# A change to a kernel

A Trainium2 kernel in Tile. Each change is traced through the code before it is run; then its result is given, and at the end why.

## The inputs

From the reference program:

~~~python
D_MODEL = 1024
BATCH = 1
SEQ = 256
DEPTH = 2
MLSTM_HEADS = 4
MLSTM_HEAD_DIM = D_MODEL // MLSTM_HEADS
MLSTM_WIDTH = MLSTM_HEADS * MLSTM_HEAD_DIM
MLSTM_CHUNK = 64
QK_CONV_WIDTH = 4
CONV_WIDTH = D_MODEL
SHORT_CONV_K = 3
D_FF = 3584
N_EXPERTS = 8
TOP_K = 2
N_DENSE = (DEPTH + 1) // 2
N_MOE = DEPTH // 2
ALPHA = (2 * DEPTH) ** 0.25
BETA = (8 * DEPTH) ** -0.25
LN_EPS = 1e-5
SPLIT_SIZES = (2 * MLSTM_WIDTH, MLSTM_WIDTH, MLSTM_WIDTH, MLSTM_HEADS, MLSTM_HEADS,
               CONV_WIDTH, CONV_WIDTH, CONV_WIDTH, D_MODEL, D_MODEL)
PROJ_WIDTH = sum(SPLIT_SIZES)
kernel_name = 'hybrid_mlstm_shortconv_moe_deepnorm'
_drawn_inputs = setup_inputs
def setup_inputs(seed: int = 0) -> dict:
    key = jax.random.key(seed)
    ks = jax.random.split(key, 20)
    f32 = jnp.float32
    nrm = lambda k, shape, scale: jax.random.normal(k, shape, f32) * scale
    D, H, W, Wc = D_MODEL, MLSTM_HEADS, MLSTM_WIDTH, CONV_WIDTH
    b_gates = jnp.concatenate(
        [nrm(ks[5], (DEPTH, H), 0.1),
         jnp.linspace(3.0, 6.0, H, dtype=f32)[None, :] + nrm(ks[6], (DEPTH, H), 0.1)], axis=-1)
    return {
        'x': nrm(ks[0], (BATCH, SEQ, D), 1.0),
        'c': nrm(ks[1], (BATCH, D), 1.0),
        'w_ada': nrm(ks[2], (DEPTH, D, 6 * D), 0.5 * D ** -0.5),
        'b_ada': nrm(ks[3], (DEPTH, 6 * D), 0.02),
        'w_in': nrm(ks[4], (DEPTH, D, PROJ_WIDTH), D ** -0.5),
        'b_gates': b_gates,
        'conv_qk': nrm(ks[7], (DEPTH, QK_CONV_WIDTH, 2 * W), QK_CONV_WIDTH ** -0.5),
        'hn_gain': 1.0 + nrm(ks[8], (DEPTH, W), 0.05),
        'conv_short': nrm(ks[9], (DEPTH, SHORT_CONV_K, Wc), SHORT_CONV_K ** -0.5),
        'w_out': nrm(ks[10], (DEPTH, D, D), BETA * D ** -0.5),
        'ln_g': 1.0 + nrm(ks[11], (DEPTH, 2, D), 0.05),
        'ln_b': nrm(ks[12], (DEPTH, 2, D), 0.02),
        'dense_w13': nrm(ks[13], (N_DENSE, D, 2 * D_FF), D ** -0.5),
        'dense_w2': nrm(ks[14], (N_DENSE, D_FF, D), BETA * D_FF ** -0.5),
        'w_router': nrm(ks[15], (N_MOE, D, N_EXPERTS), D ** -0.5),
        'moe_w13': nrm(ks[16], (N_MOE, N_EXPERTS, D, 2 * D_FF), D ** -0.5),
        'moe_w2': nrm(ks[17], (N_MOE, N_EXPERTS, D_FF, D), BETA * D_FF ** -0.5),
    }
def setup_inputs(seed=0):
    import zlib
    import numpy as np
    out = dict(_drawn_inputs(seed))
    spreads = {}
    factors = {'hn_gain': 3.098}
    for name, (base, spread) in spreads.items():
        noise = np.random.default_rng([zlib.crc32(name.encode()), seed]).standard_normal(out[name].shape)
        drawn = base * np.exp(spread * noise) if base else spread * noise
        out[name] = __import__('jax').numpy.asarray(drawn.astype(out[name].dtype))
    for name, factor in factors.items():
        out[name] = (out[name] * factor).astype(out[name].dtype)
    return out
~~~

## The kernel

This version passes the check below. Parts that the changes do not touch are left out, as marked.

~~~python
from collections import deque
from contextlib import ExitStack
import concourse.bass as bass
import concourse.tile as tile
from concourse import mybir
from concourse._compat import with_exitstack
from concourse.masks import make_identity
F32 = mybir.dt.float32
F32R = mybir.dt.float32r
BF = mybir.dt.bfloat16
I32 = mybir.dt.int32
AF = mybir.ActivationFunctionType
OP = mybir.AluOpType
AX = mybir.AxisListType
IN_ORDER = {mybir.EngineType.DVE, mybir.EngineType.Activation}
D = 1024
S = 256
H = 4
DH = 256
FF = 3584
NE = 8
KC = D // 128
STEPS = FF // 512
# ... lines 24 to 26 left out
NRAW = 4
NHI = 7
AHEAD = 4
LEAD = 1
NR = NE - 1
C_QK, C_V, C_O, C_IG, C_FG = 0, 2048, 3072, 4096, 4100
C_CB, C_CC, C_CX, C_GA, C_GB = 4104, 5128, 6152, 7176, 8200
SH_A, SC_A, G_A, SH_F, SC_F, G_F = range(6)
# ... lines 35 to 37 left out
def trunk(ctx: ExitStack, tc: tile.TileContext, x, c, w_ada, b_ada, w_in, w_gates, b_gates, conv_qk,
          hn_gain, conv_short, w_out, ln_g, ln_b, dense_w13, dense_w2, w_router, moe_w13,
          moe_w2, out):
    nc = tc.nc
    V, A, T, G = nc.vector, nc.scalar, nc.tensor, nc.gpsimd
    const = ctx.enter_context(tc.tile_pool(name="const", bufs=1))
    wts = ctx.enter_context(tc.tile_pool(name="wts", bufs=1))
    big = ctx.enter_context(tc.tile_pool(name="big", bufs=6))
    half = ctx.enter_context(tc.tile_pool(name="half", bufs=5))
    rows = ctx.enter_context(tc.tile_pool(name="rows", bufs=1))
    small = ctx.enter_context(tc.tile_pool(name="small", bufs=2))
    before_moe = ctx.enter_context(ExitStack())
    dense = before_moe.enter_context(tc.tile_pool(name="dense", bufs=1))
    psum = ctx.enter_context(tc.tile_pool(name="psum", bufs=8, space=bass.MemoryType.PSUM))
    def bank(shape=(128, 512), name="bank"):
        return psum.tile(list(shape), F32, tag="bank", name=name)
    def t8(name, dt=F32):
        return big.tile([128, KC, S], dt, tag="t8", name=name)
    def tok8(name, dt=F32):
        return big.tile([128, 2, D], dt, tag="t8", name=name)
    def h4(name, dt=F32, shape=(128, 4, S)):
        return half.tile(list(shape), dt, tag="h4", name=name)
    def bcast(src, n):
        return bass.AP(tensor=src.tensor, offset=src.offset, ap=[[0, 128], [1, n]])
    def split(hi, lo, src):
        A.copy(hi, src)
        V.tensor_tensor(lo, src, hi.bitcast(F32), op=OP.subtract)
    turns = {}
    def turn(name, n, dt, size):
        if name not in turns:
            turns[name] = [0, [wts.tile([128, size], dt, name=f"{name}{i}") for i in range(n)]]
        t = turns[name]
# ... lines 70 to 76 stand in the diff
    def convert(raw, later=False):
        a = raw.shape[1]
        hi = turn("hi", NHI, F32R, 1024).rearrange("p (a b) -> p a b", a=a)
        lo = turn("lo", NHI, F32R, 1024).rearrange("p (a b) -> p a b", a=a)
        A.copy(hi, raw)
        if not later:
            V.tensor_tensor(lo, raw, hi.bitcast(F32), op=OP.subtract)
        return (hi, lo, raw) if later else (hi, lo)
    def halves(raw):
# ... lines 86 to 104 stand in the diff
        for q, old in zip((plan, loaded, made), st[0]):
            q.clear()
            q.extend(old)
        for k, n in st[1].items():
            turns[k][0] = n
    lead = [0]
    def unit():
        for _ in range(2):
            convert_ahead(1)
            yield made.popleft()
# ... lines 115 to 124 stand in the diff
        return w.rearrange("(c p) n -> p c n", p=128)
    ident = const.tile([128, 128], F32, name="ident")
    make_identity(nc, ident)
    both = const.tile([128, 64], F32, name="both")
    V.tensor_tensor(both, ident[:, 0:64], ident[:, 64:128], op=OP.add)
    ones = const.tile([128, 128], F32, name="ones")
    V.memset(ones, 1.0)
    neghalf = const.tile([128, 1], F32, name="neghalf")
    V.memset(neghalf, -0.5)
    cT = const.tile([128, 8], F32, name="cT")
    nc.scalar.dma_start(cT, c[0].rearrange("(p j) -> p j", j=8))
    cond = const.tile([128, 8], F32, name="cond")
    A.activation(cond, cT, AF.Silu)
    z = tok8("z_in")
    nc.scalar.dma_start(z, x[0].rearrange("(t p) d -> p t d", p=128))
    def rows_to_cols(t, n, srcs):
        r = small.tile([128, 512], F32, tag="hf", bufs=2, name="prow")[0:n, 0:128]
        for d, src in srcs:
            nc.scalar.dma_start(r[d], src)
        pt = bank()
        T.transpose(pt[:, 0:n], r, ident[0:n, 0:n])
        A.copy(t, pt[:, 0:n])
    badaT = const.tile([128, 96], F32, name="badaT")
    rows_to_cols(badaT, 96, [(slice(0, 96), b_ada.rearrange("l (s p) -> (l s) p", p=128))])
    prm = [const.tile([128, 128], F32, name=f"prm{l}") for l in range(2)]
    bg = const.tile([64, 2], F32, name="bg")
    def params():
        V.memset(bg, 0.0)
        for l in range(2):
            rows_to_cols(prm[l], 128, [
                (slice(0, 64), conv_qk[l].rearrange("t (c p) -> (t c) p", p=128)),
                (slice(64, 88), conv_short[l].rearrange("t (c p) -> (t c) p", p=128)),
                (slice(88, 96), hn_gain[l].rearrange("(c p) -> c p", p=128)),
                (slice(96, 128), (ln_g, ln_b)[l].rearrange("l i (c p) -> (l i c) p", p=128))])
# ... lines 159 to 165 left out
    wr = const.tile([128, KC, NE], F32, name="wr")
    wada = [units_of(w_ada[l]) for l in range(2)]
# ... lines 168 to 171 left out
    def ada_acc(l, s, hf, accs=None):
        c0 = s * D + hf * 512
        acc = accs or [dense.tile([128, 512], F32, tag=f"acc{i}", bufs=2 - i, name=f"acc{i}") for i in range(2)]
        for jh in range(2):
            raw = load((wada[l][:, (s * 2 + hf) * 2 + jh, :], 4))
            for jj in range(4):
                j, a = jh * 4 + jj, acc[jj % 2]
                if j < 2:
                    behind(V.tensor_scalar(a, raw[:, jj], cond[:, j:j + 1], None, op0=OP.mult))
                else:
                    V.scalar_tensor_tensor(a, raw[:, jj], cond[:, j:j + 1], a, op0=OP.mult, op1=OP.add)
        if accs is None:
            V.tensor_tensor(acc[0], acc[0], acc[1], op=OP.add)
            return acc[0:1]
        return accs
    def ada_col(l, s, dst, plus, hf, accs=None):
        acc = ada_acc(l, s, hf, accs)
        def then():
            pt = bank((128, 4, 128))
            for cc in range(4):
                for i, a in enumerate(acc):
                    T.matmul(pt[:, cc, :], a[:, cc * 128:cc * 128 + 128], ones, start=i == 0, stop=i == len(acc) - 1)
            b0 = l * 48 + s * 8 + hf * 4
            V.scalar_tensor_tensor(dst[:, hf * 4:hf * 4 + 4], pt[:, :, 0], plus, badaT[:, b0:b0 + 4],
                                   op0=OP.add, op1=OP.add)
        return then
    def ada_row(l, s, dst, hf):
        c0 = s * D + hf * 512
        d = dst[:, hf * 512:hf * 512 + 512]
        nc.sync.dma_start(d, bcast(b_ada[l, c0:c0 + 512], 512))
        acc, = ada_acc(l, s, hf)
        def then():
            pt = bank()
            T.matmul(pt, ones, acc, start=True, stop=True)
            V.scalar_tensor_tensor(d, pt, 1.0, d, op0=OP.add, op1=OP.add)
        return then
    tasks, second = [], []
    def background(more=True):
        while second:
            second.pop(0)()
        if more and tasks:
            second.append(tasks.pop(0)())
# ... lines 214 to 216 left out
    def col_tasks(l, s, plus):
        dst = small.tile([128, 8], F32, tag="adac", bufs=4, name="adac")
        tasks.extend([lambda hf=hf: ada_col(l, s, dst, plus, hf) for hf in range(2)])
        return dst
    def row_tasks(l, s):
        dst = (rows if s == G_F else dense).tile([128, D], F32, tag="g1", name="g1")
        tasks.extend([lambda hf=hf: ada_row(l, s, dst, hf) for hf in range(2)])
        return dst
    def rsqrt_eps(dst, var):
        t = small.tile([128, 1], F32, tag="ve", bufs=4, name="ve")
        V.tensor_scalar(t, var, EPS, None, op0=OP.add)
        G.tensor_tensor(dst, t, neghalf, op=OP.pow)
    def stats(st, r, hf):
        V.bn_stats(st[:, hf, :], r[:, hf])
    def mean_rstd(st):
        mv = small.tile([128, 2], F32, tag="mv", name="mv")
# ... lines 233 to 236 left out
    class Norm:
        def __init__(self, tb, y, xA, g1):
            self.tb, self.y, self.xA, self.g1 = tb, y, xA, g1
            self.r = h4("r", F32, (128, 2, 512))
            self.st = small.tile([128, 2, 6], F32, tag="st", name="st")
# ... lines 242 to 263 left out
        for tb in range(2):
# ... lines 265 to 271 left out
        V.tensor_tensor(Gc, g, sc1, op=OP.mult)
        V.tensor_tensor(Bc, b, sc1, op=OP.mult)
        V.tensor_tensor(Bc, Bc, sh, op=OP.add)
        return Gc, Bc
    def affine_tile(n, m):
        return small.tile([128, 512], F32, tag="hf", bufs=2, name="hf").rearrange("p (a b) -> p a b", a=n)[:, :, 0:m]
# ... lines 278 to 282 left out
    def z_turned(tb, z, q):
        pt = bank((128, 4, 128))
        for cc in range(4):
            ch = q * 4 + cc
            T.transpose(pt[:, cc], z[:, tb, ch * 128:ch * 128 + 128], ident)
        return pt
    def h_parts(tb, q, pt, Gc, Bc, hi, lo, on_act):
        t = affine_tile(4, 128)
        for cc in range(4):
            ch = q * 4 + cc
# ... lines 293 to 328 left out
        for k2, (whi, wlo) in enumerate(unit()):
# ... lines 330 to 338 left out
    def group(hi, lo):
        out_ = group_banks()
        for kh in range(2):
# ... lines 342 to 344 left out
        T.matmul(o, ahi, whi, start=start, stop=False)
        T.matmul(o, alo, whi, start=False, stop=False)
        T.matmul(o, ahi, wlo, start=False, stop=stop)
    def proj_units(y, parts, k0, ahi, alo, start, stop):
        for tb in range(2):
# ... lines 350 to 356 left out
    def gates(mix, l, hi, lo):
# ... lines 358 to 365 left out
        for src, dst in ((slice(4, 8), slice(0, 4)), (slice(0, 4), slice(32, 36))):
# ... lines 367 to 379 left out
        A.activation(e, e, AF.Ln, bias=1.0)
        V.scalar_tensor_tensor(f, f, 0.0, e, op0=OP.min, op1=OP.subtract)
        V.tensor_tensor_scan(bb, ones[0:4, 0:1].to_broadcast([4, S]), f, 0.0, op0=OP.mult, op1=OP.add)
        V.tensor_tensor(r, r, bb, op=OP.subtract)
        V.tensor_tensor_scan(M, r, r, 0.0, op0=OP.max, op1=OP.max)
        V.tensor_tensor(e, bb, M, op=OP.add)
# ... lines 386 to 388 left out
        def then():
            pc = bank((128, 2, 36))
# ... lines 391 to 394 left out
    def qk_conv(mix, cpads, l, gi, banks, dst):
        for b in range(2):
            cp = cpads[(gi * 2 + b) % 2]
            A.copy(cp[:, :, 3:3 + S], banks[b])
            for m in range(2):
                ch = gi * 4 + b * 2 + m
# ... lines 401 to 406 left out
    def head_scores(mix, h, q, k, M, gcol):
# ... lines 408 to 412 left out
        A.activation(W, W, AF.Exp, scale=-1.0)
# ... lines 414 to 416 left out
        ps = bank()
# ... lines 418 to 426 left out
        for tb in range(2):
# ... lines 428 to 451 left out
        pt = bank((128, 2, S))
        for tb in range(2):
# ... lines 454 to 457 left out
    def mixer(ctx, l, z, norms, Gc, Bc, xA, g1):
# ... lines 459 to 531 left out
        for h2 in range(2):
# ... lines 533 to 540 left out
            for i in range(2):
                up = upads[0]
                V.tensor_tensor(up[:, :, 2:2 + S], b[i], cc[:, 2 * i:2 * i + 2], op=OP.mult)
                for m in range(2):
                    ch = 64 + h2 * 4 + i * 2 + m
# ... lines 546 to 570 left out
            for i in range(2):
                A.activation(sa[:, 2 * i:2 * i + 2], b[i], AF.Sigmoid)
                for m in range(2):
                    ch = i * 2 + m
# ... lines 575 to 594 left out
    def ffn(norms, gb, Gc, Bc, l, g1):
# ... lines 596 to 638 left out
        prev = (0, *up_tokens())
        xA = residual(z, *gb)
        for j in range(1, STEPS):
# ... lines 642 to 654 left out
            prev = (j, ghi, glo)
# ... lines 656 to 660 left out
    def moe(ctx, norms, gb, Gc, Bc, l, g1):
# ... lines 662 to 664 left out
        def h_out(tb, q, pt, on_act):
            for cc in range(4):
                ch = q * 4 + cc
# ... lines 668 to 682 left out
        const = ctx.enter_context(tc.tile_pool(name="mconst", bufs=1))
        small = ctx.enter_context(tc.tile_pool(name="msmall", bufs=2))
        xgs = ctx.enter_context(tc.tile_pool(name="xgs", bufs=1))
        iota8 = const.tile([128, 2, NE], F32, name="iota8")
        G.iota(iota8, pattern=[[0, 2], [1, NE]], base=0, channel_multiplier=0, allow_small_or_imprecise_dtypes=True)
        slots = [const.tile([128, 128], F32, name=f"slots{i}") for i in range(3)]
# ... lines 689 to 693 left out
        before = const.tile([128, 128], BF, name="before")
        V.memset(before, 1.0)
        G.affine_select(before, before, pattern=[[1, 128]], compare_op=OP.is_gt, fill=0.0, base=0,
                        channel_multiplier=-1)
# ... lines 698 to 714 left out
        pt = bank((128, 2, NE))
        for tb in range(2):
            T.transpose(pt[:, tb], lgT[:, tb * 128:tb * 128 + 128], ident[0:NE, 0:NE])
# ... lines 718 to 722 left out
        for i in range(2):
            V.tensor_reduce(m[i], lg, axis=AX.X, op=OP.max)
            V.tensor_tensor(eq, lg, m[i].to_broadcast([128, 2, NE]), op=OP.is_equal)
            V.scalar_tensor_tensor(eq, eq, -float(NE), iota8, op0=OP.mult, op1=OP.add)
            V.tensor_reduce(ix, eq, axis=AX.X, op=OP.min)
            V.tensor_tensor(oh[i], eq, ix.to_broadcast([128, 2, NE]), op=OP.is_equal)
            if i == 0:
                V.scalar_tensor_tensor(lg, oh[0], -3.0e38, lg, op0=OP.mult, op1=OP.add)
        mask = r8("mask", dt=BF)
        V.tensor_tensor(mask, oh[0], oh[1], op=OP.add)
        pp = bank((128, 3, NE))
        for o, parts in ((2, ((ones_b, 0), (ones_b, 1))), (0, ((before, 0),)), (1, ((ones_b, 0), (before, 1)))):
            for i, (w, tb) in enumerate(parts):
                T.matmul(pp[:, o], w, mask[:, tb], start=i == 0, stop=i == len(parts) - 1)
        pos = r8("pos")
        V.scalar_tensor_tensor(pos, mask, -OFF, pp[:, 0:2], op0=OP.mult, op1=OP.add)
        gate = r8("gate")
        pos_r, gate_r = r8("pos_r", NR), r8("gate_r", NR)
        pos_x, gate_x = r8("pos_x", 1), r8("gate_x", 1)
# ... lines 742 to 746 left out
        def order():
            key = const.tile([128, NR], F32, name="key")
            V.scalar_tensor_tensor(key, cnt[:, 0:NR], float(NE), iota8[:, 0, 0:NR], op0=OP.mult, op1=OP.subtract)
            above = const.tile([128, NR, NR], F32, name="above")
            V.tensor_tensor(above, key[:, None, :].to_broadcast([128, NR, NR]),
                            key[:, :, None].to_broadcast([128, NR, NR]), op=OP.is_gt)
            rank = const.tile([128, NR], F32, name="rank")
            V.tensor_reduce(rank, above, axis=AX.X, op=OP.add)
            sel_r = const.tile([128, NR, NR], F32, name="sel_r")
            V.tensor_tensor(sel_r, rank[:, None, :].to_broadcast([128, NR, NR]),
                            iota8[:, 0, 0:NR][:, :, None].to_broadcast([128, NR, NR]), op=OP.is_equal)
            def ranked(src, dst):
                t = small.tile([128, NR, NR], F32, tag="rk", name="rk")
                V.tensor_tensor(t, sel_r, src[:, None, 0:NR].to_broadcast([128, NR, NR]), op=OP.mult)
                V.tensor_reduce(dst, t, axis=AX.X, op=OP.add)
            eid = const.tile([128, NR], F32, name="eid")
            ranked(iota8[:, 0], eid)
            V.tensor_copy(ints[:, 0:NR], eid)
            cs = const.tile([128, NR], F32, name="cs")
            ranked(cnt, cs)
            over = const.tile([128, 3], F32, name="over")
            V.tensor_scalar(over[:, 0:1], cnt[:, NR:NE], 128.0, None, op0=OP.is_gt)
# ... lines 769 to 775 left out
            V.tensor_scalar(light, heavy, -1.0, 1.0, op0=OP.mult, op1=OP.add)
            few = const.tile([128, 2], F32, name="few")
            for i, n in enumerate((5, 3)):
                V.tensor_scalar(few[:, i:i + 1], cs[:, NR - n:NR - n + 1], 64.0, None, op0=OP.is_gt)
            V.scalar_tensor_tensor(few[:, 0:1], few[:, 0:1], heavy, few[:, 1:2], op0=OP.mult, op1=OP.add)
            V.scalar_tensor_tensor(few[:, 0:1], light, 3.0, few[:, 0:1], op0=OP.mult, op1=OP.add)
            V.scalar_tensor_tensor(most, most, 5.0, few[:, 0:1], op0=OP.mult, op1=OP.add)
            V.tensor_copy(ints[:, NR:NE], most)
# ... lines 784 to 786 left out
            for dst, src, o0, o6 in ((pos_x, pos_r, -128.0, -64.0), (gate_x, gate_r, 0.0, 0.0)):
                V.tensor_scalar(dst, col(src, 0), o0, heavy, op0=OP.add, op1=OP.mult)
                t = small.tile([128, 2, 1], F32, tag="px", name="px")
                V.tensor_scalar(t, col(src, NR - 1), o6, light, op0=OP.add, op1=OP.mult)
                V.tensor_tensor(dst, dst, t, op=OP.add)
        bits, sets = deque(), {}
        def xset(odd):
            odd %= 2
            if odd not in sets:
                lo_pool, tag = ((big, "t8"), (xgs, "xg"))[odd]
                sets[odd] = (big.tile([128, 2 * D], F32R, tag="t8", name="x_hi"),
                             lo_pool.tile([128, 2 * D], F32R, tag=tag, name="x_lo"))
            return sets[odd]
        def narrow(pieces):
            return pieces[0][2] is slots[2]
        def places(blocks, dt):
            Dm = small.tile([128, 2, len(blocks), 128], dt, tag="Dm", bufs=1, name="Dm")
            for tb in range(2):
                for i, pieces in enumerate(blocks):
                    w = 64 if narrow(pieces) else 128
                    for c, (pc, gc, slot) in enumerate(pieces):
                        V.tensor_scalar(Dm[:, tb, i, c * w:c * w + w], slot[:, 0:w], pc[:, tb], None, op0=OP.is_equal)
            return [Dm[:, tb].rearrange("p n s -> p (n s)") for tb in range(2)]
        def xviews(odd, n):
            return [t.rearrange("p (k n s) -> p k n s", k=KC, s=128)[:, :, 0:n] for t in xset(odd)]
        def gather_z(block, odd):
            Dm, (hi, lo) = places([[block]], F32), xviews(odd, 1)
            for c2 in range(KC // 2):
                t = affine_tile(2, 128)
                cs = slice(2 * c2, 2 * c2 + 2)
                for i2 in range(2):
                    ch = 2 * c2 + i2
                    pt = bank((128, 128))
                    for tb in range(2):
                        T.matmul(pt, z[:, tb, ch * 128:ch * 128 + 128], Dm[tb], start=tb == 0, stop=tb == 1)
# ... lines 822 to 852 stand in the diff
            return out_
        def back(block):
            pc, gc, slot = block
            pt = bank()
            for tb in range(2):
                t = small.tile([128, 128], F32, tag="Gt", name="Gt")
                V.tensor_scalar(t, slot, pc[:, tb], gc[:, tb], op0=OP.is_equal, op1=OP.mult)
                T.transpose(pt[:, tb * 128:tb * 128 + 128], t, ident)
            gs = small.tile([128, 1], F32, tag="gs", bufs=4, name="gs")
            V.tensor_reduce(gs, pt[:, 0:S], axis=AX.X, op=OP.add)
            DT = small.tile([128, S], F32, tag="DT", bufs=3, name="DT")
            V.tensor_scalar(DT, pt[:, 0:S], 0.0, None, op0=OP.is_gt)
            return gs, DT
        def block_passes(o, hi, lo, whi, wlo, start, stop):
            if lo is None:
                T.matmul(o, hi, whi, start=start, stop=False)
                T.matmul(o, hi, wlo, start=False, stop=stop)
            else:
                passes(o, hi, lo, whi, wlo, start, stop)
        def up(j, xs):
            s = [small.tile([128, 512], F32, tag="ms", bufs=4, name="ms") for _ in xs]
            for c0 in (j * 512, FF + j * 512):
                parts = two_units() if len(xs) > 1 else (hl for _ in range(2) for hl in unit())
                for i, (hi, lo, bl) in enumerate(xs):
                    src, dst = bank(), s[i]
                    for k2, (whi, wlo) in enumerate(parts):
                        for kk in range(2):
                            k = k2 * 2 + kk
                            block_passes(src, hi[:, k], None if lo is None else lo[:, k], whi[:, kk], wlo[:, kk],
                                         k == 0, k == KC - 1)
                    if c0 == FF + j * 512:
                        V.tensor_tensor(dst, src, dst, op=OP.mult)
                    elif lo is None:
                        t = small.tile([128, 512], F32, tag="ms", bufs=4, name="mt")[0:64]
                        A.copy(t, src[64:128])
                        V.tensor_tensor(t, src[0:64], t, op=OP.add)
                        for n in range(2):
                            A.activation(dst[n * 64:n * 64 + 64], t, AF.Silu)
                    else:
                        A.activation(dst, src, AF.Silu)
            return s
        def turned(xs, s):
            out_ = []
            for i, (hi, lo, bl) in enumerate(xs):
                n = 64 if lo is None else 128
                pt = bank((128, 4, n))
                for cc in range(4):
                    sc = s[i][:, cc * 128:cc * 128 + 128]
                    if lo is None:
                        T.matmul(pt[:, cc], sc, both, start=True, stop=True)
                    else:
                        T.transpose(pt[:, cc], sc, ident)
                ghi = small.tile([128, 4, 128], F32R, tag="mg_hi", bufs=3, name="mg_hi")
                if lo is None:
                    split(ghi[:, :, 0:64], ghi[:, :, 64:128], pt)
                    out_.append((ghi, None))
                else:
                    glo = small.tile([128, 4, 128], F32R, tag="mg_lo", bufs=2, name="mg_lo")
# ... lines 911 to 916 stand in the diff
                    for y, (ghi, glo) in zip(ys, gs_):
                        cc = 2 * u + kk
                        for hf_ in range(2):
                            hs = slice(hf_ * 512, hf_ * 512 + 512)
                            block_passes(y[hf_], ghi[:, cc], None if glo is None else glo[:, cc], whi[:, 0, hs],
                                         wlo[:, 0, hs], j == 0 and cc == 0, j == STEPS - 1 and cc == 3)
                    if bits:
                        bits.popleft()()
        def combine(y, gs, DT):
            ys = h4("ys", F32, (128, 2, 512))
            for hf_ in range(2):
                V.scalar_tensor_tensor(ys[:, hf_], y[hf_], gs, g1[:, hf_ * 512:hf_ * 512 + 512], op0=OP.mult,
                                       op1=OP.mult)
            def add(tb, hf_):
                if True:
                    po = bank()
                    T.matmul(po, DT[:, tb * 128:tb * 128 + 128], ys[:, hf_], start=True, stop=True)
                    a = acc[:, tb, hf_ * 512:hf_ * 512 + 512]
                    V.tensor_tensor(a, po, a, op=OP.add)
            bits.extend([lambda tb=tb, hf_=hf_: add(tb, hf_) for tb in range(2) for hf_ in range(2)])
        def bits_left(n):
            while len(bits) > n:
                bits.popleft()()
        def last_norm():
            raw = turn("raw", NRAW, F32, 2048)
            g, b = raw[:, 0:D], raw[:, D:2 * D]
            nc.sync.dma_start(g, bcast(ln_g[l, 1], D))
            nc.sync.dma_start(b, bcast(ln_b[l, 1], D))
            for tb in range(2):
                st = small.tile([128, 2, 6], F32, tag="fst", name="fst")
                r = acc[:, tb].rearrange("p (a b) -> p a b", a=2)
                for hf_ in range(2):
                    stats(st, r, hf_)
                mv, rstd = mean_rstd(st)
                for hf_ in range(2):
                    hs = slice(hf_ * 512, hf_ * 512 + 512)
                    o = acc[:, tb, hs]
                    V.scalar_tensor_tensor(o, o, mv[:, 0:1], g[:, hs], op0=OP.subtract, op1=OP.mult)
                    V.scalar_tensor_tensor(o, o, rstd, b[:, hs], op0=OP.mult, op1=OP.add)
                    nc.sync.dma_start(out[0].rearrange("(t p) d -> p t d", p=128)[:, tb, hs], o)
        def dyn(w, e):
# ... lines 958 to 966 stand in the diff
            if j == STEPS - 1:
                for y, b_ in zip(ex.ys, ex.bk):
                    bits_left(4)
                    combine(y, *b_)
# ... lines 971 to 981 stand in the diff
                    at[ex, j]()
            finish(*prev)
            bits_left(0)
        def steps_of(*exs):
            return [(ex, j) for ex in exs for j in range(STEPS)]
        x_last = [gather_z((col(pos, last), col(gate, last), slots[0]), 0)]
        convert_ahead(NHI)
        order_.close()
        V.tensor_tensor(e2, m[1], m[0], op=OP.subtract)
        A.activation(e2, e2, AF.Exp)
        V.tensor_scalar(p[1], e2, 1.0, None, op0=OP.add)
        V.reciprocal(p[0], p[1])
        V.tensor_tensor(p[1], e2, p[0], op=OP.mult)
        for i in range(2):
            V.tensor_tensor(oh[i], oh[i], p[i].to_broadcast([128, 2, NE]), op=OP.mult)
        V.tensor_tensor(gate, oh[0], oh[1], op=OP.add)
        gate0 = r8("gate0")
        V.tensor_copy(gate0, gate)
        order()
        hhi, hlo = tok8("h_hi", F32R), tok8("h_lo", F32R)
        for tb in range(2):
            for q in range(2):
                pt = bank((128, 4, 128))
                for cc in range(4):
                    T.transpose(pt[:, cc], hf[:, q * 4 + cc, tb * 128:tb * 128 + 128], ident)
                ds = slice(q * 512, q * 512 + 512)
                split(hhi[:, tb, ds], hlo[:, tb, ds], pt.rearrange("p a b -> p (a b)"))
        acc = residual(z, *gb)
        regs = [nc.values_load(ints[0:1, r:r + 1], engines=[mybir.EngineType.SP], min_val=0, max_val=last)
                for r in range(NR)]
        w_r = [(dyn(moe_w13, r), dyn(moe_w2, r)) for r in regs]
# ... lines 1013 to 1034 stand in the diff
            rs, at, before, groups = list(range(NR - 2, 0, -1)), {}, (ex[-1], 3), 0
            while rs:
                blocks, first = [], rs[0]
                while rs and len(blocks) < 2:
                    n = 2 if rs[0] > NR - narrow else 1
# ... lines 1040 to 1046 stand in the diff
                before, groups = (ex[(rs or [0])[0] + 1], 2), groups + 1
# ... lines 1048 to 1053 stand in the diff
            V.memset(ctr, 0.0)
            V.memset(gate0[:, :, last:NE], 0.0)
            with tc.For_i(0, NE, 1) as e:
                one = small.tile([128, 2, NE], F32, tag="one", name="one")
                V.tensor_scalar(one, iota8, ctr, None, op0=OP.is_equal)
                pg = small.tile([128, 3, 2, 1], F32, tag="pg", name="pg")
                for i, src in enumerate((pos, gate0, gate)):
                    t = small.tile([128, 2, NE], F32, tag="one2", name="one2")
                    V.tensor_tensor(t, one, src, op=OP.mult)
                    V.tensor_reduce(pg[:, i], t, axis=AX.X, op=OP.add)
                V.tensor_scalar(ctr, ctr, 1.0, None, op0=OP.add)
# ... lines 1065 to 1071 stand in the diff
                        ys = [[bank(), bank()] for _ in bls]
                    down(j, ys, gs_)
                for y, bl in zip(ys, bls):
                    combine(y, *back(bl))
                    bits_left(0)
            last_norm()
        x0, xx, x6 = x_first
        choice = nc.values_load(ints[0:1, NR:NE], min_val=0, max_val=9)
        ways = [lambda: ranked([x0, xx], [x6], 5), lambda: ranked([x0, xx], [x6], 3),
                lambda: ranked([x0, xx], [x6], 1), lambda: ranked([x0], [x6], 3),
                lambda: ranked([x0], [xx, x6], 1), general]
        def choose(n):
            if n == len(ways) - 1:
                ways[n]()
            else:
                with tc.If(choice < n + 1) as cond_:
                    ways[n]()
                with cond_.Else():
                    choose(n + 1)
        choose(0)
    def ffn_units(steps, lag=1):
# ... lines 1093 to 1106 stand in the diff
    def expect_start(kh):
        us = mixer_units(0)
        plan.extend([us[kh], us[2 + kh], us[4 + kh]])
        if kh == 1:
            plan.extend(us[6:])
            plan.extend(layer_units(dense_w13, dense_w2))
            plan.extend(mixer_units(1))
            plan.extend(layer_units(moe_w13[NE - 1], moe_w2[NE - 1]))
    sh0, sc0 = (small.tile([128, 8], F32, tag="adac", bufs=4, name="adac") for _ in range(2))
    def cond_half(hf):
        parts = []
        for s, dst, plus in ((SH_A, sh0, 0.0), (SC_A, sc0, 1.0)):
            a = h4("accs", F32, (128, 2, 512))
            parts.append(ada_col(0, s, dst, plus, hf, [a[:, 0], a[:, 1]]))
        for then in parts:
            then()
    def first_residual(z):
        xA = tok8("xA")
        V.tensor_scalar(xA, z, ALPHA, None, op0=OP.mult)
        return xA
    norms = None
    for l in range(2):
# ... lines 1129 to 1134 left out
        g1 = row_tasks(l, G_A)
# ... lines 1136 to 1138 left out
        norms, gb = mixer(l, z, norms, Gc, Bc, res, g1)
# ... lines 1140 to 1146 left out
_INS = ['x', 'c', 'w_ada', 'b_ada', 'w_in', 'w_gates', 'b_gates', 'conv_qk', 'hn_gain', 'conv_short', 'w_out', 'ln_g',
        'ln_b', 'dense_w13', 'dense_w2', 'w_router', 'moe_w13', 'moe_w2']
def _laid_out(inputs):
    import numpy as np
    a = {n: np.asarray(v) for n, v in inputs.items()}
# ... lines 1152 to 1154 left out
    a['w_gates'] = w_in[:, :, C_IG:C_IG + 8].reshape(2, KC, 128, 8).transpose(0, 2, 1, 3)
    a['w_ada'] = a['w_ada'].reshape(2, 128, 2, 4, 12, 512).transpose(0, 4, 2, 1, 3, 5).reshape(2, 24, 128, 2048)
    a['w_out'] = a['w_out'].reshape(2, 4, 2, 128, D).transpose(0, 1, 3, 2, 4).reshape(2, 4, 128, 2048)
    def up(w):
        n = w.shape[0]
        return w.reshape(n, 2, 4, 128, 2 * STEPS, 512).transpose(0, 4, 1, 3, 2, 5).reshape(n, 4 * STEPS, 128, 2048)
    def down(w):
        n = w.shape[0]
        return w.reshape(n, 2 * STEPS, 2, 128, D).transpose(0, 1, 3, 2, 4).reshape(n, 2 * STEPS, 128, 2048)
    a['dense_w13'], a['dense_w2'] = up(a['dense_w13'])[0], down(a['dense_w2'])[0]
    a['moe_w13'], a['moe_w2'] = up(a['moe_w13'][0]), down(a['moe_w2'][0])
    return a
_OUTS = [((1, 256, 1024), 'float32')]
def kernel(**inputs):
# ... lines 1169 to 1176 left out
    for name in _INS:
        a = _np.ascontiguousarray(inputs[name])
        arrays[f"in_{name}_dram"] = a
        args.append(nc.dram_tensor(f"in_{name}_dram", a.shape, _mybir.dt.from_np(a.dtype), kind="ExternalInput").ap())
    for i, (shape, dtype) in enumerate(_OUTS):
        dt = _mybir.dt.from_np(_np.dtype(dtype))
        args.append(nc.dram_tensor(f"out_{i}_dram", shape, dt, kind="ExternalOutput").ap())
# ... lines 1184 to 1186 left out
    got = tuple(r.results[0][f"out_{i}_dram"] for i in range(len(_OUTS)))
    return got[0]
~~~

## The check

Each version is built for the chip and then run in the instruction-level simulator with its race detector on. The run must end, and the outputs must be finite and agree with the reference within bounds. A version can fail by a data race, a semaphore race, a deadlock, NaN or inf, wrong values, a read of memory that it has not written, or a refusal by the build. The simulator fills memory that was never written with NaN and refuses most reads of bytes that still belong to an earlier tile. Tile gives a tile its slot at its first write; tiles of one tag take their slots in the order in which the code first writes them, while other ready work may be reordered; a deadlock over slots is found when the kernel is built.

## Change 1, to the kernel above

~~~diff
--- before.py
+++ after.py
@@ -70,7 +70,7 @@
         t[0] += 1
         return t[1][t[0] % n]
     def load(unit_):
-        src, a = unit_
+        src, a = unit_[0:2]
         raw = turn("raw", NRAW, F32, 2048)
         nc.sync.dma_start(raw, src)
         return raw.rearrange("p (a b) -> p a b", a=a)
@@ -86,19 +86,22 @@
         n = raw.shape[1] // 2
         return [raw[:, i * n:i * n + n] for i in range(2)]
     plan, loaded, made = deque(), deque(), deque()
+    kinds = {"split": False, "plain": True}
     def next_half():
         load_ahead(1)
-        return convert(loaded.popleft(), True)
+        return convert(loaded.popleft()[0], True)
     def low(hi, lo, raw):
         V.tensor_tensor(lo, raw, hi.bitcast(F32), op=OP.subtract)
         return hi, lo
     def load_ahead(n):
         while len(loaded) < n and plan:
-            loaded.extend(halves(load(plan.popleft())))
+            unit_ = plan.popleft()
+            loaded.extend((h, unit_[2]) for h in halves(load(unit_)))
     def convert_ahead(n):
         while len(made) < n and (loaded or plan):
             load_ahead(1)
-            made.append(convert(loaded.popleft()))
+            raw, kind = loaded.popleft()
+            made.append((raw, None) if kinds[kind] else convert(raw))
     def state():
         return [list(q) for q in (plan, loaded, made)], {k: t[0] for k, t in turns.items()}
     def restore(st):
@@ -115,10 +118,10 @@
             convert_ahead(lead[0])
     def two_units():
         return [hl for _ in range(2) for hl in unit()]
-    def cols(w, group):
-        return [(w[:, group * 2 + kh, :], 4) for kh in range(2)]
-    def rows_of(w, u0, n=2):
-        return [(w[:, u0 + u, :], 2) for u in range(n)]
+    def cols(w, group, kind="split"):
+        return [(w[:, group * 2 + kh, :], 4, kind) for kh in range(2)]
+    def rows_of(w, u0, n=2, kind="split"):
+        return [(w[:, u0 + u, :], 2, kind) for u in range(n)]
     def units_of(w):
         return w.rearrange("u p n -> p u n")
     def kview(w):
@@ -822,31 +825,43 @@
                     affine(t[:, i2], pt, Gc[:, ch:ch + 1], Bc[:, ch:ch + 1], i2 == 0)
                 split(hi[:, cs, 0], lo[:, cs, 0], t)
             return hi[:, :, 0], lo[:, :, 0], block
-        def gather(blocks, odd, spread=True):
+        def gather(blocks, odd, spread=True, plain=False, both_ways=False):
             n = len(blocks)
             Dm, xs = places(blocks, F32R), xviews(odd, n)
             alike = [narrow(pieces) for pieces in blocks]
             runs = [slice(0, n)] if len(set(alike)) == 1 else [slice(i, i + 1) for i in range(n)]
             def channel(ch):
                 pt = bank((128, 2, n, 128))
-                for o, h in enumerate((hhi, hlo)):
-                    for tb in range(2):
-                        T.matmul(pt[:, o].rearrange("p n s -> p (n s)"), h[:, tb, ch * 128:ch * 128 + 128], Dm[tb],
-                                 start=tb == 0, stop=tb == 1)
                 copy = A.copy if ch % 2 == 0 else V.tensor_copy
                 for r in runs:
+                    together = plain and alike[r.start]
+                    for o, h in enumerate((hhi, hlo)):
+                        dst = pt[:, 0 if together else o, r].rearrange("p n s -> p (n s)")
+                        for tb in range(2):
+                            T.matmul(dst, h[:, tb, ch * 128:ch * 128 + 128], Dm[tb][:, r.start * 128:r.stop * 128],
+                                     start=tb == 0 and not (together and o), stop=tb == 1 and not (together and not o))
+                for r in runs:
+                    if plain and alike[r.start]:
+                        for i in range(r.start, r.stop):
+                            copy(x_plain[i][:, ch], pt[:, 0, i])
+                        continue
                     for c, d in enumerate(xs):
                         if alike[r.start]:
                             copy(d[:, ch, r].rearrange("p n (o s) -> p n o s", o=2),
                                  pt[:, :, r, c * 64:c * 64 + 64].rearrange("p o n s -> p n o s"))
                         else:
                             copy(d[:, ch, r], pt[:, c, r])
+                    if both_ways and alike[r.start]:
+                        V.tensor_tensor(x_last_rank[:, ch], pt[:, 1, r.start, 64:128],
+                                        xs[1][:, ch, r.start, 0:64].bitcast(F32), op=OP.add)
             bits.extend([lambda ch=ch: channel(ch) for ch in range(KC)])
             if not spread:
                 bits_left(0)
             out_ = []
             for i, pieces in enumerate(blocks):
-                if narrow(pieces):
+                if narrow(pieces) and plain:
+                    out_ += [(x_plain[i][:, :, c * 64:c * 64 + 64], None, pc) for c, pc in enumerate(pieces)]
+                elif narrow(pieces):
                     out_ += [(d[:, :, i], None, pc) for d, pc in zip(xs, pieces)]
                 else:
                     out_.append((*(d[:, :, i] for d in xs), pieces[0]))
@@ -911,6 +926,45 @@
                     split(ghi, glo, pt)
                     out_.append((ghi, glo))
             return out_
+        def side_by_side(o, act, w, n, start, stop):
+            for c in range(2):
+                T.matmul(o[c * 64:c * 64 + 64, 0:n], act, w[:, c * n:c * n + n], start=start, stop=stop)
+        def up_plain(x):
+            s = small.tile([128, 512], F32, tag="ms", bufs=4, name="ms")[:, 0:256]
+            for i in range(2):
+                src = bank()
+                for k2, (raw, _) in enumerate(hl for _ in range(2) for hl in unit()):
+                    for kk in range(2):
+                        k = k2 * 2 + kk
+                        side_by_side(src, x[:, k], raw[:, kk], 256, k == 0, k == KC - 1)
+                if i == 0:
+                    A.activation(s, src[:, 0:256], AF.Silu)
+                else:
+                    V.tensor_tensor(s, src[:, 0:256], s, op=OP.mult)
+            return s
+        def turned_plain(s):
+            pt = bank((128, 2, 128))
+            for c in range(2):
+                T.transpose(pt[:, c], s[:, c * 128:c * 128 + 128], ident)
+            g = small.tile([128, 2, 128], F32, tag="mg", bufs=2, name="mg")
+            A.copy(g, pt)
+            return g
+        def down_plain(j, y, g):
+            for u in range(2):
+                for kk, (raw, _) in enumerate(unit()):
+                    side_by_side(y, g[:, kk, u * 64:u * 64 + 64], raw[:, 0], 512, j == 0 and u + kk == 0,
+                                 j == STEPS - 1 and u + kk == 2)
+                    if bits:
+                        bits.popleft()()
+        def combine_plain(y, gs, DT):
+            ys = h4("ys", F32, (128, 512))
+            V.scalar_tensor_tensor(ys, y, gs, g1_halves, op0=OP.mult, op1=OP.mult)
+            def add(tb, hf_):
+                po, ps = bank(), slice(hf_ * 64, hf_ * 64 + 64)
+                T.matmul(po, DT[ps, tb * 128:tb * 128 + 128], ys[ps], start=True, stop=True)
+                a = acc[:, tb, hf_ * 512:hf_ * 512 + 512]
+                V.tensor_tensor(a, po, a, op=OP.add)
+            bits.extend([lambda tb=tb, hf_=hf_: add(tb, hf_) for tb in range(2) for hf_ in range(2)])
         def down(j, ys, gs_):
             for u in range(2):
                 for kk, (whi, wlo) in enumerate(unit()):
@@ -958,9 +1012,20 @@
             return w[bass.ds(e, 1)].rearrange("o u p n -> p (o u) n")
         last = NE - 1
         class Expert:
-            def __init__(self, w, xs):
-                self.w, self.xs, self.ys, self.bk = w, xs, [], []
+            def __init__(self, w, xs, kind="split"):
+                self.w, self.xs, self.ys, self.bk, self.kind = w, xs, [], [], kind
+            @property
+            def plain(self):
+                return kinds[self.kind]
         def finish(ex, j, gs_):
+            if ex.plain:
+                if j == 0:
+                    ex.ys.append(bank())
+                down_plain(j, ex.ys[0], gs_)
+                if j == STEPS - 1:
+                    bits_left(4)
+                    combine_plain(ex.ys[0], *ex.bk[0])
+                return
             if j == 0:
                 ex.ys.extend([bank(), bank()] for _ in gs_)
             down(j, ex.ys, gs_)
@@ -971,11 +1036,11 @@
         def run(items, at):
             prev = None
             for ex, j in items:
-                s = up(j, ex.xs)
+                s = up_plain(ex.xs[0][0]) if ex.plain else up(j, ex.xs)
                 background()
                 if prev:
                     finish(*prev)
-                prev = (ex, j, turned(ex.xs, s))
+                prev = (ex, j, turned_plain(s) if ex.plain else turned(ex.xs, s))
                 if j == 1:
                     ex.bk.extend(back(bl) for _, _, bl in ex.xs)
                 if (ex, j) in at:
@@ -1013,22 +1078,32 @@
         def ranked_block(r):
             return col(pos_r, r), col(gate_r, r), slots[0]
         def first_and_last():
-            return gather([[ranked_block(0)], [(pos_x, gate_x, slots[2]), (*ranked_block(NR - 1)[0:2], slots[2])]], 1)
+            return gather([[ranked_block(0)], [(pos_x, gate_x, slots[2]), (*ranked_block(NR - 1)[0:2], slots[2])]], 1,
+                          both_ways=True)
+        x_plain = [h4("x_plain", F32, (128, KC, 128)) for _ in range(2)]
+        h_ = h4("x_last_rank", F32, (128, 2, 512))
+        x_last_rank, g1_halves = h_[:, 0].rearrange("p (k s) -> p k s", s=64), h_[:, 1]
+        for c in range(2):
+            A.copy(g1_halves[c * 64:c * 64 + 64], g1[c * 64:c * 64 + 64, c * 512:c * 512 + 512])
         x_first = []
         e_last = Expert(None, x_last)
         run(steps_of(e_last), {(e_last, 2): lambda: x_first.extend(first_and_last())})
-        plan.extend(ffn_units([(w_r[0], 0), (w_r[NR - 1], 0)])[0:NHI // 2 + NRAW])
+        plan.extend(ffn_units([(w_r[0], 0, "split"), (w_r[NR - 1], 0, "last rank")])[0:NHI // 2 + NRAW])
         convert_ahead(NHI)
         load_ahead(2 * NRAW)
         early = state()
         def follow(items, at):
             restore(early)
             lead[0] = LEAD
-            plan.extend(ffn_units([(ex.w, j) for ex, j in items])[NHI // 2 + NRAW:])
+            plan.extend(ffn_units([(ex.w, j, ex.kind) for ex, j in items])[NHI // 2 + NRAW:])
             run(items, at)
         def ranked(x_0, x_6, narrow):
+            kinds["last rank"] = len(x_6) == 1
+            if len(x_6) == 1:
+                x_6 = [(x_last_rank, None, x_6[0][2])]
             xs = [x_0] + [[] for _ in range(NR - 2)] + [x_6]
-            ex = [Expert(w, x) for w, x in zip(w_r, xs)]
+            ex = [Expert(w, x, "plain" if r >= NR - narrow else "split") for r, (w, x) in enumerate(zip(w_r, xs))]
+            ex[-1].kind = "last rank"
             items = steps_of(*ex[:0:-1])
             for j in range(STEPS):
                 items.insert(int(j * (narrow / 2 + 2)) + j, (ex[0], j))
@@ -1040,7 +1115,7 @@
                     blocks.append([rs.pop(0) for _ in range(n)])
                 def fetch(blocks=blocks, odd=groups):
                     got = gather([[(*ranked_block(r)[0:2], slots[2 if r >= NR - narrow else 0]) for r in b]
-                                  for b in blocks], odd)
+                                  for b in blocks], odd, plain=True)
                     for r, x in zip((r for b in blocks for r in b), got):
                         ex[r].xs.append(x)
                 at[before] = fetch
@@ -1048,6 +1123,7 @@
             follow(items, at)
             last_norm()
         def general():
+            kinds["last rank"] = False
             for q in (plan, loaded, made):
                 q.clear()
             ctr = const.tile([128, 1], F32, name="ctr")
@@ -1065,7 +1141,7 @@
                 bls = [(pg[:, 0], pg[:, 1 + i], slots[i]) for i in range(2)]
                 xs = gather([[bl] for bl in bls], 0, False)
                 ys = []
-                plan.extend(ffn_units([((dyn(moe_w13, e), dyn(moe_w2, e)), j) for j in range(STEPS)], 0))
+                plan.extend(ffn_units([((dyn(moe_w13, e), dyn(moe_w2, e)), j, "split") for j in range(STEPS)], 0))
                 for j in range(STEPS):
                     gs_ = turned(xs, up(j, xs))
                     if j == 0:
@@ -1093,14 +1169,14 @@
         out_ = []
         for i in range(len(steps) + lag):
             if i < len(steps):
-                (w13, _), j = steps[i]
-                out_ += cols(w13, j) + cols(w13, STEPS + j)
+                (w13, _), j, kind = steps[i]
+                out_ += cols(w13, j, kind) + cols(w13, STEPS + j, kind)
             if i >= lag:
-                (_, w2), j = steps[i - lag]
-                out_ += rows_of(w2, j * 2)
+                (_, w2), j, kind = steps[i - lag]
+                out_ += rows_of(w2, j * 2, 2, kind)
         return out_
     def layer_units(w13, w2):
-        return ffn_units([((units_of(w13), units_of(w2)), j) for j in range(STEPS)])
+        return ffn_units([((units_of(w13), units_of(w2)), j, "split") for j in range(STEPS)])
     def mixer_units(l):
         win = units_of(w_in[l])
         return [u for group in range(len(IN_GROUPS)) for u in cols(win, group)] + rows_of(units_of(w_out[l]), 0, 4)
~~~

### Trace

1. The hunks, in order.
- `load`, `cols`, `rows_of`, `ffn_units`, `layer_units`: units carry a third field, `kind`.
- `kinds` dict; `loaded` holds `(half, kind)`; `convert_ahead` puts `(raw, None)` into `made` for plain kinds.
- `gather`: matmuls per run `r`, `together` accumulation into `pt[:, 0]`, copies into `x_plain`, a `both_ways` add into `x_last_rank`.
- New `side_by_side`, `up_plain` (tag `ms`), `turned_plain` (new tag `mg`, 2 × 1 KiB), `down_plain`, `combine_plain` (tag `h4`, `g1_halves`, `DT[ps]`, `gs`).
- `Expert.kind`, `finish`, `run`: plain path, one bank for `ys`.
- Three new `h4` tiles: two `x_plain`, one `h_`; `g1_halves` copied from `g1`.
- Early plan with `"last rank"`; `ranked` and `general` set `kinds["last rank"]`.

2. Is `kinds["last rank"]` read before it is set? Early plan, lag 1: i=0 gives 4 units of rank 0 (split), i=1 gives 4 units "last rank", then rows. The cut is `NHI // 2 + NRAW` = 3 + 4 = 7 units. `convert_ahead(7)` pops 7 halves; the 4 split units hold 8 halves, so only `"split"` is looked up, provided `made` starts empty. `load_ahead(8)` stores kinds without a lookup. Every branch sets the key before `follow`. No KeyError arises here.

3. Lifetime of raw slots. `turn("raw", NRAW, ...)` hands out four fixed tiles in rotation; they are persistent tiles, so dependencies follow program order. Before the change, a popped half was read by `convert` at once, so `made` held copies. Now `made` may hold a view of the raw tile itself. Does a later `load` overwrite it before the matmuls that read it are traced?

After `convert_ahead(NHI)`: units u0..u3 sit in slots a, b, c, d; `made` has 7 converted halves; `loaded` has 1 half. `load_ahead(8)` wants more, but the plan has only u4..u6 left: they go to a, b, c, whose halves were all converted. `loaded` = u3b, u4 ×2, u5 ×2, u6 ×2. Slot d still holds u3b.

4. Inside `unit()`: the printed lines are `convert_ahead(1)`, `yield made.popleft()`, and `convert_ahead(lead[0])` at an indent of 12 spaces, which is inside the `for`. Lines 112 to 114 print no `load_ahead(AHEAD)`; hunk context begins at line 115 with `convert_ahead(lead[0])`, and line 114 is the yield. So loads come only from `load_ahead(1)` inside `convert_ahead` on these lines; uses of `AHEAD` elsewhere are not printed. With `LEAD` = 1, `made` runs one half ahead. In `up_plain` the halves are consumed lazily from a generator, so the matmuls on a half are traced before the generator resumes. At most one or two raw slots are outstanding when a new load takes the next of four. In `two_units()` four halves are collected first, but that path is split, with converted copies: 4 + 1 ≤ NHI 7. A plain lead half taken at the end of a split phase needs one slot. `last_norm` takes a raw slot after the plan is empty. The rotation does not overwrite a pending half.

5. Order of kinds against consumption. `run` does up(i), finish(i−1), matching `ffn_units` with lag 1. Items start with `(ex[0], 0)` (insert at 0) and then `(ex[6], 0)` (j=1 inserts at index ≥ 3), matching the early plan. For `[xx, x6]` the last rank is split with two blocks.

6. Maths of `up_plain`. `x[:, k]` is [128, 64] F32; `raw[:, kk]` is [128, 512]. Column half c goes to partitions c·64..c·64+63, columns 0:256. The Trainium skill, "PSUM — Partial Sum Buffer", says a first matmul clears written-bits only in the quadrants it writes, so the two groups (quadrants 0–1 and 2–3) stay independent. `s[c·64+t, f]` holds feature c·256+f.

7. `turned_plain`: `g[p, c', c·64+t]` = feature c·256 + c'·128 + p. In `down_plain`, unit u, half kk carries w2 rows of chunk 2u+kk, i.e. u·256 + kk·128 + p; the operand `g[:, kk, u*64:...]` is c'=kk, c=u. These agree. `start` at u+kk==0, `stop` at u+kk==2 are the first and last trips. `y[c·64+t]` holds output columns c·512...

8. `combine_plain` needs `gs` and `DT` valid on partitions 64..127 too. `back` uses the whole `slot` (128 wide); with `slots[2]` the old narrow path contracted hi and lo rows over 128 partitions, which requires slots[2] to repeat at 64; its definition is left out. `DT[ps]` and `ys[ps]` both start at partition 64, a legal row tile. The two `add` calls of different row tiles write separate `bank()` tiles. `g1_halves[c·64..]` = `g1[..., c·512...]`, a broadcast row, written before first use.

9. `gather`, flags. Together case: o=0 start at tb 0, o=1 no start, stop only at o=1, tb 1: one four-matmul group. Mixed runs: run 0 finishes before run 1's start clears bits, data stays. With `together`, `pt[:, 0, i]` only is read. Shape (128, 2, 2, 128) is 512 fp32, one bank. `both_ways`: `xs[1][..., 0:64]` holds the hi part of piece 1 (o=0, c=1), `pt[:, 1, r, 64:128]` its lo part; one PSUM input. Sum is correct.

10. Is `x_plain` overwritten while in use? With narrow=5: rs 5..1; test `rs[0] > 2`: blocks [5,4],[3,2], then [1]; fetch 1 at (ex6, 3), and the second group is wide. Narrow=3: `rs[0] > 4`: [5,4],[3]; then [2],[1]. Only the first fetch writes `x_plain`, while ex6 reads `x_last_rank`. Narrow=1: `x_plain` is never written, and never read. Each branch writes before reading. A tile first written inside an If branch and allocated outside: the Trainium skill does not say how that is handled.

11. Slots of tag `h4`, `bufs=5`. Live through the branches: `x_plain[0]`, `x_plain[1]`, `h_`, leaving two for `ys`. `bits_left(4)` leaves up to four adds of one earlier `ys` pending, so two are needed; the down loop pops four bits per step, and drains them sooner. Whether `hf` or other MoE tiles occupy `h4` is in left-out lines; `hf` is [128, KC, S] = 8 KiB, a `t8` size. The Norm `r` tiles end before. Count 3 + 2 = 5 fits exactly.

12. SBUF growth: `mg` 2 KiB per partition in `msmall`; the total cannot be formed. PSUM: plain experts hold one bank rather than two. Precision: plain fp32 matmuls replace split passes.

13. Weighing. No printed line gives a certain fault. Riskiest new access: raw slots read directly by TensorE, closed by lazy consumption in `up_plain`/`down_plain` and `LEAD = 1` against `NRAW = 4`. Remaining risks are build-time: the exact `h4` count, 2 KiB of extra SBUF, and tiles spanning branches. The forecast is a pass.

Verdict before the run: it passes the check (chance of passing: 62 in 100).

### Result

The version deadlocked.

~~~text
DeadlockException: Deadlock detected!
Tile ys_31267 (needed by I-29643, BassTileConditionalBlock from kernel.py::1163) is waiting for a slot of tag 'h4' of pool 'half' (bufs=5); only 1 of that tag's slots is held (by x_last_rank_8076), but this control-flow block can't start until as many are free as its body uses.
If the tiles on a line above must be live at the same time, raise bufs= for their tag or give some of them another tag.
  line 1260, in kernel: with _tile.TileContext(nc) as tc:
~~~

## Trying a fix

The message says that ys_31267, needed by conditional block I-29643, waits for a slot of tag 'h4' (pool 'half', bufs=5). Only x_last_rank_8076 holds one, so four are free and the block wants more. `h_` is written before the branches and read inside them. The change's `x_plain` tiles are first written by `gather` inside a branch, so in a body that writes them they join the two or more `ys` tiles in the demand. The block must reserve that demand before it starts, and likely reserves all five slots, as it could before the change. The held `h_` sets the fault off. A repair must remove slot demand from the branches. Two reused `ys` tiles, two `x_plain` and `h_` make exactly five; writing all before the branches leaves no `h4` allocation inside and needs no space.

~~~diff
--- before.py
+++ after.py
@@ -958,5 +958,6 @@
                         bits.popleft()()
         def combine_plain(y, gs, DT):
-            ys = h4("ys", F32, (128, 512))
+            ys_two.rotate(1)
+            ys = ys_two[0][:, 0]
             V.scalar_tensor_tensor(ys, y, gs, g1_halves, op0=OP.mult, op1=OP.mult)
             def add(tb, hf_):
@@ -978,5 +979,6 @@
                         bits.popleft()()
         def combine(y, gs, DT):
-            ys = h4("ys", F32, (128, 2, 512))
+            ys_two.rotate(1)
+            ys = ys_two[0]
             for hf_ in range(2):
                 V.scalar_tensor_tensor(ys[:, hf_], y[hf_], gs, g1[:, hf_ * 512:hf_ * 512 + 512], op0=OP.mult,
@@ -1086,4 +1088,7 @@
         for c in range(2):
             A.copy(g1_halves[c * 64:c * 64 + 64], g1[c * 64:c * 64 + 64, c * 512:c * 512 + 512])
+        ys_two = deque(h4("ys", F32, (128, 2, 512)) for _ in range(2))
+        for t in (*ys_two, *x_plain):
+            V.memset(t, 0.0)
         x_first = []
         e_last = Expert(None, x_last)
~~~

All five `h4` slots are taken before the conditional block, and no printed line in it claims another. Rotation over two `ys` tiles is safe: `bits_left(4)` issues the adds of the combine before last, so the overwrite is traced after its readers. SBUF does not grow. The risk is an older `h4` tile still live in left-out code, or a later fault that the deadlock hid, such as values or slots on the plain path. Chance of passing: 77 in 100.

The patched version passed the check.

The pass bears out that `h4` demand inside the branches, beside the slot that `h_` held, was the fault, and the patch cures it for the check; nothing was run on a chip. The size of the block's claim stays unprinted, but four free slots did not meet it. "A repair must remove slot demand from the branches" is too strong: reducing it enough would do, and the message also offers another tag for some of the tiles, such as `h_`, or a larger `bufs`. The `x_plain` memsets were not tested alone. Given up: fresh `ys` slots, so a third combine waits for the first's adds. While `h_` and both `x_plain` tiles hold slots, fresh `ys` tiles would have had only two slots too.

## Why change 1 failed

The rule comes from the message: a control-flow block starts only when as many slots of a tag are free as its body still needs, beside those that its own tiles already hold. A body that calls `h4("ys", ...)` 7 or 8 times, as each `ranked` branch does, can therefore claim more than the tiles live in program order. Before the change the branches also took `ys` there, but likely no `h4` tile was held across the `If`, so every slot was free.

On a chip. The build stops while the instructions are being ordered, so no program exists and nothing reaches a chip.

The trace in hindsight. Step 11 went wrong: "leaving two for `ys`" and "Count 3 + 2 = 5 fits exactly." It counted tiles live in program order, not the slots that the block's body uses.

It also listed `x_plain[0]` and `x_plain[1]` as live through the branches. They get slots only at their first write, inside the block. In the patched version five does fit, because the same two `ys` tiles are used again and all five tiles are written before the block.

Step 10 met the question of a tile that is allocated outside a branch and first written inside it, and left it without an answer.

The printed code showed what was new: `h_` is written before `choose(0)` and read within it, while `combine` and `combine_plain` inside still call `h4("ys", ...)`. Step 13 listed "the exact `h4` count" and "tiles spanning branches" as separate risks, did not join them, and forecast a pass.

The run of the patched version showed no second fault.

To carry over. When a change adds a tile that is held across a control-flow block such as a `tc.If`, or makes the block's body take more tiles, count that tag's free slots at block entry against the slots that the body uses beside those that its own tiles already hold; a body that takes fresh tiles of the tag again and again may use more than its live tiles suggest. A count of tiles live in program order that just fits does not by itself show that the block can start.
